# A change to a kernel

A Trainium2 kernel in raw Bass. Each change is traced through the code before it is run; then its result is given, and at the end why.

## The inputs

From the reference program:

~~~python
D_MODEL = 1024
BATCH = 1
SEQ = 256
DEPTH = 1
CHUNK = 64
N_MIXERS = 3
PLE_DIM = 256
D_FF = 4 * D_MODEL
NORM_EPS = 1e-6
SSM_GROUP = 16
SSM_GROUPS = D_MODEL // SSM_GROUP
SSM_STATE = 64
DT_MIN = 1e-3
DT_MAX = 1e-1
CONV_WIDTH = 3
FOX_HEAD_DIM = 64
FOX_HEADS = D_MODEL // FOX_HEAD_DIM
Q_BLOCK = 128
N_SSM_LAYERS = len(range(0, DEPTH, N_MIXERS))
N_CONV_LAYERS = len(range(1, DEPTH, N_MIXERS))
N_FOX_LAYERS = len(range(2, DEPTH, N_MIXERS))
DEPTH_2 = 2
GRID_W = 64
CTX_LEN = 256
HEAD_DIM = 64
BRANCH_WIDTH = D_MODEL // 2
FOURIER_GROUP_DIM = 64
FOURIER_GROUPS = BRANCH_WIDTH // FOURIER_GROUP_DIM
CONV_WIDTH_2 = BRANCH_WIDTH
CONV_KERNEL = 31
GQA_Q_HEADS = BRANCH_WIDTH // HEAD_DIM
GQA_GROUP = 4
GQA_KV_HEADS = GQA_Q_HEADS // GQA_GROUP
DIFF_QK_DIM = HEAD_DIM
DIFF_V_DIM = 2 * HEAD_DIM
DIFF_HEADS = BRANCH_WIDTH // DIFF_V_DIM
N_BRANCH = 4
FFN_HIDDEN = -(-8 * D_MODEL // (3 * 256)) * 256
ROPE_BASE = 10000.0
AXIS_ROT_DIM = HEAD_DIM // 2
EPS = 1e-6
def setup_inputs(seed=0):
    out = dict(first_inputs(seed))
    for name, value in second_inputs(seed + 1).items():
        if name != "x":
            out[name + "_2"] = value
    return out
def setup_inputs(seed=0):
    import zlib
    import numpy as np
    out = dict(_drawn_inputs(seed))
    spreads = {}
    factors = {'norm_ple': 8.0,
     'ssm_lam_re': 8.0,
     'ssm_lam_im': 2.874,
     'ssm_log_dt': 2.889,
     'ssm_b_re': 3.976,
     'ssm_b_im': 3.963,
     'ssm_c_re': 4.088,
     'ssm_c_im': 3.996,
     'norm_mix_2': 8.0,
     'conv_b_2': 8.0,
     'conv_ln_g_2': 8.0,
     'conv_ln_b_2': 8.0,
     'q_norm_2': 8.0,
     'k_norm_2': 8.0,
     'lam_q1_2': 4.267,
     'lam_k1_2': 3.067,
     'lam_q2_2': 3.862,
     'lam_k2_2': 5.504,
     'diff_norm_2': 8.0,
     'norm_ffn_2': 6.947,
     'final_norm_2': 2.908}
    for name, (base, spread) in spreads.items():
        noise = np.random.default_rng([zlib.crc32(name.encode()), seed]).standard_normal(out[name].shape)
        drawn = base * np.exp(spread * noise) if base else spread * noise
        out[name] = __import__('jax').numpy.asarray(drawn.astype(out[name].dtype))
    for name, factor in factors.items():
        out[name] = (out[name] * factor).astype(out[name].dtype)
    return out
~~~

## The kernel

This version passes the check below. Parts that the changes do not touch are left out, as marked.

~~~python
from contextlib import ExitStack
import numpy as np
import concourse.bass as bass
from concourse import mybir
F32 = mybir.dt.float32
F32R = mybir.dt.float32r
I32 = mybir.dt.int32
ALU = mybir.AluOpType
ACT = mybir.ActivationFunctionType
AX_X = mybir.AxisListType.X
P = 128
D = 1024
KD = D // P
SEQ = 256
CTX = 256
# ... lines 16 to 34 left out
RING = 4
SLOT = 2048
# ... lines 37 to 75 left out
def build(nc, A, out, spill):
    ctx = ExitStack()
    with ctx:
# ... lines 79 to 91 left out
        def sem(name):
            return ctx.enter_context(nc.semaphore(name))
# ... lines 94 to 101 left out
        x, x_at, _ = at("x", [P, KD, SEQ + CTX])
        raw, raw_at, _ = at("raw", [P, RING, SLOT])
# ... lines 104 to 111 left out
        gb = ctx.enter_context(nc.psum_tensor("gb", [P, 4, 512], F32))
        mb = ctx.enter_context(nc.psum_tensor("mb", [P, 4, 512], F32))
        def area(start, limit):
            o = [start]
            def take(name, shape, dt=F32):
                t, _, e = at(name, shape, dt, offset=o[0])
# ... lines 118 to 274 left out
        s_ac = sem("ada_group_copied")
# ... lines 276 to 399 left out
        glu = A["ssm_w_glu"][0]
# ... lines 401 to 404 left out
        def phase(*a, **k):
            phases.append(Phase(*a, **k))
            return phases[-1]
        p_glu = phase("glu", 8, 4, lambda it, j: cols(glu, it * 512 + (j // 2) * 256 + (0 if j % 2 else D)),
# ... lines 409 to 411 left out
        p_m2 = phase("mlp2", 16, 8,
                     lambda it, j: m2v[:, j % 4, :, bass.ds(it * 512 + (j // 4) * 256, 256)],
                     [KD] * 8, 256, units=4)
        p_pl = phase("ple", 8, 4, lambda it, j: cols(plw if j % 2 else plg, it * 512 + (j // 2) * 256),
                     [KD, 2, KD, 2], 256)
        L2 = []
        for l in range(LAYERS):
# ... lines 419 to 435 left out
            heads("zf", 2, COL["four"])
            heads("gkv", 1, COL["gkv"])
            heads("gq", 2, COL["gq"])
            branch(0)
            branch(2)
            heads("dq", 2, COL["dq"])
            heads("dk", 2, COL["dk"])
            heads("dv", 2, COL["dv"])
            branch(1)
            branch(3)
            q["wo"] = phase(f"out{l}", 4, 4, lambda it, j, wo=wo: cols(wo, it * 1024 + j * 256), [KD] * 4, 256)
            for half, (t0, nt, ns) in enumerate(((0, 12, (12,)), (12, 10, (8, 2)))):
                c0 = t0 * P
                for i, n in enumerate(ns):
                    q["f1", half, i] = phase(
                        f"ffn1_{l}{half}{i}", n, min(4, n),
                        lambda it, j, c0=c0, f1=f1, f3=f3: cols(f3 if j % 2 else f1, it * 512 + (c0 + (j // 2) * 256)),
                        [KD] * min(4, n), 256)
                    c0 += n * P
                q["f2", half] = phase(
                    f"ffn2_{l}{half}", 8, 4,
                    lambda it, j, t0=t0, nt=nt, f2v=f2v: f2v[:, t0:t0 + nt, bass.ds(it * 512 + j * P, P)],
                    [nt] * 4, P)
            L2.append(q)
        m0 = u0 = 0
        for p in phases:
            p.m0, p.u0, p.g = m0, u0, []
# ... lines 463 to 469 stand in the diff
        def ring_ada():
            ada_g.append(len(RINGSEQ))
            RINGSEQ.append(("ada", len(ada_g) - 1))
# ... lines 473 to 490 stand in the diff
            o = HOME.get(n, 0) if T == SEQ else 0
            return slice(o, o + T)
        def b0(l):
            return HOME["layer"] if l else 0
        def rawv(slot, kt, ncol=256):
            return raw[:, slot, 0:kt * ncol].rearrange("p (k n) -> p k n", k=kt)
        def half_shape(p, j):
            return (p.kts[j], P) if p.cols == 256 else (p.kts[j] // 2, p.cols)
        def raw_half(p, it, j, h):
            kt, n = half_shape(p, j)
            r = rawv(p.g[it * p.body + j] % RING, p.kts[j], p.cols)
            return r[:, :, h * P:h * P + P] if p.cols == 256 else r[:, h * kt:(h + 1) * kt, :]
        def split_half(t, p, j, h):
            kt, n = half_shape(p, j)
            o = h * (SLOT // 2)
            return t[:, (p.m0 + j) % 2, o:o + kt * n].rearrange("p (k n) -> p k n", k=kt)
        NVEC = 5 + 2 + 9
        TABLES_AT = 40
        def layer_T(l):
            return SEQ + CTX if l == 0 else SEQ
        def load(sp, g):
            if g == 0:
                sp.wait_ge(s_U, 1)
            if g >= RING:
                last = RINGSEQ[g - RING]
                if last[0] == "ada":
                    sp.wait_ge(ada_used, last[1] + 1)
# ... lines 518 to 540 left out
        for g in range(len(RINGSEQ)):
            landed_by.append((landed_by[g - RING] if g >= RING else 0) + (32 if in_two(g) else 16))
        def ring_landed(eng, g):
            eng.wait_ge(landed[g % RING], landed_by[g])
        def has_landed(eng, p, it, j):
            ring_landed(eng, p.g[it * p.body + j])
        ada_acc = [gb[:, 3, 0:256], mb[:, 2, 0:256], mb[:, 3, 0:256], mb[:, 2, 0:256]]
        ada_out = [gb[:, 3, 256:320], mb[:, 2, 256:320], mb[:, 3, 256:320], mb[:, 2, 320:384]]
        def ada_block(pe, n):
            i, (n0, n1) = next((i, g) for i, g in enumerate(GROUPS_ADA) if g[0] <= n < g[1])
            ring_landed(pe, ada_g[n])
            if n == n0 and i == 3:
                pe.wait_ge(s_mod, 2)
            W, b, o = rawv(ada_g[n] % RING, KD), n - n0, ada_acc[i]
            for k in range(KD):
                c = 32 * (k % 4)
                ins = nc.tensor.matmul(o[c:c + 32, :], sc[:, k, 30 - 2 * b:62 - 2 * b], W[:, k, :],
                                       start=(b == 0 and k < 4), stop=(n == n1 - 1 and k >= 4))
            ins.then_inc(ada_used, 1)
        def ada_copy(act, i):
            act.wait_ge(ada_used, GROUPS_ADA[i][1])
            act.wait_ge(s_at, i)
            nc.scalar.copy(adat[:, :], ada_acc[i]).then_inc(s_ac, 1)
        def ada_select(pe, i):
            pe.wait_ge(s_ac, i + 1)
            for b in range(2):
                ins = nc.tensor.matmul(ada_out[i][:, 32 * b:32 * b + 32], adat[:, b * P:b * P + P],
                                       const[:, C_SEL:C_END], start=True, stop=True)
            ins.then_inc(s_at, 1)
        def lag_view(i, b):
            return mb[:, 1 + 2 * i, 256 * b:256 * b + 256]
        v_bank = [mb[:, 0, :], mb[:, 1, :], mb[:, 2, :], mb[:, 0, :]]
# ... lines 573 to 581 stand in the diff
            a, h = FINAL[n]
            eng.wait_ge(s_on2, n + 1)
            hs = slice(512 * h, 512 * h + 512)
            eng.dma_start(out[0, a * P:(a + 1) * P, hs], onat[:, a, hs]).then_inc(s_out, 16)
        @block.sync
        def _(sp):
            sp.dma_start(const[:, 0:C_DFT], A["consts"][:, 0:C_DFT]).then_inc(s_const, 16)
            vec = [(0, "b_ada_2", 96), (96, "norm_mix", 8), (104, "norm_ffn", 8), (112, "norm_ple", 8),
                   (120, "norm_final", 8)]
            vec3 = [("norm_mix_2", 16), ("norm_ffn_2", 16), ("final_norm_2", 8), ("conv_b_2", 8),
                    ("conv_ln_g_2", 8), ("conv_ln_b_2", 8), ("c_2", 8), ("c_ctx_2", 8), ("diff_norm_2", 2)]
            def rows(name):
                a = A[name]
                if len(a.shape) == 2:
                    a = a.rearrange("l n -> (l n)")
                return a.rearrange("(r p) -> r p", p=P)
            sp.dma_start(lnat[:, 0, :], A["ssm_lam_re"][0].rearrange("(q g) p -> q (g p)", g=2)).then_inc(s_lnat, 16)
            sp.wait_ge(s_lnat, 16 * 3)
            xc = A["x"][0].rearrange("(c j) d -> j c d", j=CH)
            for ri, name in enumerate(("ssm_b_re", "ssm_b_im")):
                bn = A[name][0].rearrange("(q g) p h -> (g p) q h", g=2)
                for r in range(2):
                    sp.dma_start(Bn[:, ri, 16 * r:16 * r + 16, :], bn[:, 16 * r:16 * r + 16, :]).then_inc(s_Bn, 16)
            rowg = A["norm_mix"][0].rearrange("(q g h) -> g q h", g=2, h=GH)
            for g in range(2):
                sp.dma_start(gain[64 * g:64 * g + 64, :, :], rowg[g].partition_broadcast(64)).then_inc(s_Bn, 16)
            for j in range(CH):
                sp.dma_start(h32[:, CH - 1 - j, :], xc[j]).then_inc(s_h32[j // 2], 16)
# ... lines 610 to 654 left out
        def unit_view(p, j, T):
            return gb[:, 2 * unit(p, j)[0], 0:T]
        def tview(p, j, nt):
            b = 2 * unit(p, j)[0]
            return gb[:, b:b + 2, :].rearrange("p b (t n) -> p (b t) n", n=256)[:, 0:nt, :]
# ... lines 660 to 668 left out
        def gview(p, j, T):
            b = 2 * unit(p, j)[0]
            if T == 256 and p.units == 1:
                return gb[:, b, :].rearrange("p (b t) -> p b t", b=2)
            return gb[:, b:b + 2, 0:T]
# ... lines 674 to 692 left out
        def gemm_act(act, p, evac, before=None, tail=None, split_first=True):
# ... lines 694 to 726 left out
        NORMS = [(1, SEQ, True), (1, SEQ, True)]
# ... lines 728 to 745 left out
        def norm_act(act, n, src, ring, ready=None):
            kt, T, _ = NORMS[n]
# ... lines 748 to 785 left out
        def unused_products(n):
            for _ in range(n):
                nc.tensor.matmul(gb[:, 2, 0:2 * P], ones[:, :], ones[:, :].unsqueeze(1).to_broadcast([P, 2, P]),
# ... lines 789 to 797 left out
        def norm_sums_pe(pe, n, ring):
            kt, T, _ = NORMS[n]
# ... lines 800 to 857 left out
        def rms_dve(dve, T1, n, dg, count, eps):
            rms_head_dve(dve, T1, n, dg, count, eps)
            dve.wait_ge(s_rb, n + 1)
        def rms_head_dve(dve, T1, n, dg, count, eps):
            kt, T, _ = NORMS[n]
# ... lines 863 to 865 left out
            T1.add(nc.vector.tensor_scalar(rs[:, 0, 0:nt], total, 1.0 / count, eps, ALU.mult, ALU.add))
            T1.wait()
            ps = gb[:, 1, 448:464] if n in (0, 1, 5) else mb[:, nt - 1, 448:464]
# ... lines 869 to 871 left out
        def first_rms_dve(dve, T1):
# ... lines 873 to 882 left out
            inverse = gb[:, 1, 464:470]
            rsqrt_beside(T1, six[0], six[1], *(gb[:, 1, 448 + 8 * i:454 + 8 * i] for i in range(2)), last=inverse)
# ... lines 885 to 927 left out
        def operand_act(act, n, ring, shift=None):
            _, T, _ = NORMS[n]
# ... lines 930 to 939 left out
        def norm_dve(dve, T1, n, gain, ring, dg, shift=None):
            _, T, _ = NORMS[n]
# ... lines 942 to 983 left out
        ITEMS = []
        nsc = 0
        for l in range(LAYERS):
            for kind, nh in (("g", 8), ("d", 4)):
                for t in range(4 if l == 0 else 2):
                    keys = (0, SEQ + CTX) if t < 2 else (SEQ, SEQ + CTX)
                    for h in range(nh):
                        ITEMS.append((l, kind, t, h, keys, nsc))
# ... lines 992 to 999 left out
        def scores_pe(pe, c0, keys, two_):
# ... lines 1001 to 1003 left out
            o = [gb[:, (c0 + e) % 4, 0:k1 - k0] for e in range(2)]
# ... lines 1005 to 1024 left out
        def exponential(act, n, c):
# ... lines 1026 to 1028 left out
            nc.scalar.activation(probs[:, c % PROBS, 0:nk(n)], gb[:, c % 4, 0:nk(n)], ACT.Exp,
                                 bias=mx[:, 0, c % 8:c % 8 + 1], scale=1.0,
                                 accum_out=mx[:, 1, c % 8:c % 8 + 1]).then_inc(s_ex, 1)
        def row_maximum(dve, n, c):
# ... lines 1033 to 1035 left out
            nc.vector.tensor_reduce(mx[:, 0, c % 8:c % 8 + 1], gb[:, c % 4, 0:nk(n)], AX_X, ALU.max, negate=True)\
# ... lines 1037 to 1055 left out
        def grouped_pe(pe, l):
            mine = pairs(l)
            def outputs(n0, n1):
                _, _, t, h, (k0, k1), _ = ITEMS[n0]
# ... lines 1060 to 1071 left out
            for i in range(len(mine) + LAG + 1):
                if i < len(mine):
                    _, _, t, h, keys, c0 = ITEMS[mine[i][0]]
# ... lines 1075 to 1087 left out
        def grouped_act(act, l):
# ... lines 1089 to 1095 left out
            for i in range(len(mine) + LAG + 1):
# ... lines 1097 to 1102 left out
                if i >= LAG + 1:
                    n0 = mine[i - LAG - 1][0]
                    _, _, t, h, _, _ = ITEMS[n0]
# ... lines 1106 to 1108 left out
        def grouped_dve(dve, D1, l):
            mine = pairs(l)
            v = nc.vector
            for i in range(len(mine) + LAG + 2):
# ... lines 1113 to 1117 left out
                if i >= LAG + 2:
                    n0 = mine[i - LAG - 2][0]
                    _, _, t, h, _, _ = ITEMS[n0]
# ... lines 1121 to 1132 left out
        def diff_pe(pe, l):
            mine = items(l, "d")
            def outputs(n):
                _, _, t, h, (k0, k1), _ = ITEMS[n]
# ... lines 1137 to 1145 left out
            for i in range(len(mine) + 3):
                if i < len(mine):
                    _, _, t, h, keys, c0 = ITEMS[mine[i]]
# ... lines 1149 to 1163 left out
        def diff_act(act, l):
            mine = items(l, "d")
            for i in range(len(mine) + 3):
# ... lines 1167 to 1177 left out
                if i >= 3:
                    n = mine[i - 3]
                    _, _, t, h, _, _ = ITEMS[n]
# ... lines 1181 to 1248 left out
                for t in range(nt):
                    ts = slice(t * P, t * P + P)
                    for k in range(KD):
                        nc.tensor.matmul(g[:, t, :], xh[:, k, ts], H[:, k], start=(k == 0), stop=False)
                        nc.tensor.matmul(g[:, t, :], xl[:, k, ts], H[:, k], start=False, stop=False)
                        ins = nc.tensor.matmul(g[:, t, :], xh[:, k, ts], L[:, k], start=False, stop=(k == KD - 1))
                ins.then_inc(mm_done, 2)
        def all_drained(eng, p):
            u = p.u0 + p.n // p.units
            for b in range(2):
                n = (u + 1 - b) // 2
                if n:
                    eng.wait_ge(drained[b], n)
        def X2(n, T):
            return lambda j, k: (xh[:, k, home(n, T)], xl[:, k, home(n, T)])
        def XM(T):
            return lambda j, k: (brh[:, k, home("layer", T)], brl[:, k, home("layer", T)]) if k < 4 else X2("layer", T)(j, k)
        def XB(n, T, hi=brh, lo=brl, place="layer"):
            return lambda j, k: (hi[:, k, home(place, T)], lo[:, k, home(place, T)]) if j % 2 else X2(n, T)(j, k)
        def shift_of(l, c):
            return lambda k, i: mod[:, l, c + k, i:i + 1]
        def gain_of(l, c):
            return lambda k, i: msc[:, l, c, k, i:i + 1]
        def layer_pe(pe, l):
            q, T = L2[l], layer_T(l)
            nt = T // P
            n0 = 2 + 3 * l
# ... lines 1276 to 1283 stand in the diff
            heads_pe(pe, l, "zf", nt)
            def dft_tokens(s_):
                if s_ == 0:
                    pe.wait_ge(s_tab, 16)
                    pe.wait_ge(s_mod, 4)
                else:
                    pe.wait_ge(s_brh, 4 * (BRN[l][0] - nt // 2 + s_))
                    pe.wait_ge(s_brl, 4 * (BRN[l][0] - nt // 2 + s_))
                for f in range(4):
                    if s_ == 0 and f == 0:
                        wait_drained(pe, q["zf"], 0, 0, 1)
                    if s_ == 0 and f == 2:
                        all_drained(pe, q["zf"])
                    for g in range(2):
                        for par in range(2):
                            z = zf[:, 2 * s_ + par, f * P + 64 * g:f * P + 64 * g + 64]
                            c = g * SEQ + par * P
                            for ri in range(2):
                                t = C_DFT + (2 * par + ri) * P
                                ins = nc.tensor.matmul(mb[64 * ri:64 * ri + 64, f, c:c + P], z, const[:, t:t + P],
                                                       start=True, stop=True)
                ins.then_inc(s_d1, 1)
            def dft_groups(s_):
                pe.wait_ge(s_d1c, 2 * l + s_ + 1)
                for f in range(4):
                    for g in range(2):
                        ins = nc.tensor.matmul(mb[64 * g:64 * g + 64, f, 0:SEQ], const[:, C_DIM:C_DIM + 64],
                                               dft1[:, 2 * f + g, :], start=True, stop=True)
# ... lines 1312 to 1345 left out
        def final_transposes(it, j):
            p = L2[LAYERS - 1]["f2", 1]
            i = 4 * it + j
            for k in ([i - 1] if i else []) + ([KD - 1] if i == KD - 1 else []):
                wait_drained(nc.tensor, p, k // 4, k % 4, 1)
                for a in range(2):
                    dst = gb[:, 1, a * P:a * P + P] if k == KD - 1 else mb[:, 2 * a + k // 4, (k % 4) * P:(k % 4) * P + P]
# ... lines 1353 to 1360 left out
        def branch4(pe, l, b, before=None):
# ... lines 1362 to 1371 left out
        for l in range(LAYERS):
# ... lines 1373 to 1376 left out
            BRN.append(row)
# ... lines 1378 to 1394 left out
        def transposes_pe(pe, l, kind, i0, i1):
            if i0 == 0:
                pe.wait_ge(s_qn, 2 * l + (1 if kind == "g" else 2))
            for i in range(i0, i1):
                src, hi, lo, w, ntk, _ = tlist(l, kind)[i]
# ... lines 1400 to 1425 left out
        def ffn2_pe(pe, p, T, pairs, after=None):
# ... lines 1427 to 1448 left out
        def layer_act(act, l):
# ... lines 1450 to 1459 left out
            gemm_act(act, q["cv"], pair_tanh(act, q["cv"], T, th2),
                     lambda it, j: ada_copy(act, 3) if l == 0 and j == 3 else None)
# ... lines 1462 to 1531 left out
        def final_view(a, part):
            return (mb[:, 2 * a, :], mb[:, 2 * a + 1, 0:3 * P], gb[:, 1, a * P:a * P + P])[part]
# ... lines 1534 to 1576 left out
        def modulation_part(dve, D1, i):
            l, (n0, n1) = i // 2, GROUPS_ADA[i]
# ... lines 1579 to 1617 left out
        def layer_dve(dve, D1, l):
# ... lines 1619 to 1726 left out
            def taps(n):
                for _ in range(n):
# ... lines 1729 to 1753 left out
            for _ in head_norm(gkv, P, 4, qkg[:, l, 1, :], tmpk):
                pass
            for _ in rotate(gkv, P, tmpk):
# ... lines 1757 to 1761 left out
            def beside_0(pair):
                if pair == 3:
                    return
                for _ in range(HEAD_STEPS if pair < 2 else 99):
# ... lines 1766 to 1816 left out
            for _ in rotating:
# ... lines 1818 to 1820 left out
            for _ in rotate(dk, BW, tmpd):
# ... lines 1822 to 1864 left out
            for _ in range(2):
                next(merging)
            branch_dve(1, lambda pair: [next(merging, None) for _ in range(3)])
            for _ in merging:
# ... lines 1869 to 1927 left out
        def _(act):
# ... lines 1929 to 1962 left out
            nc.scalar.copy(x[:, :, 0:SEQ], gb[:, :, :].rearrange("p b (k t) -> p (b k) t", k=2)).then_inc(s_x1, 1)
# ... lines 1964 to 1971 left out
            def turn_lags(i):
                act.wait_ge(s_KT, i + 1)
                banks = ((mb[:, 1, :], mb[:, 3, :]), (gb[:, 1, :], gb[:, 2, :]))[i]
# ... lines 1975 to 1988 left out
            nc.scalar.copy(fac[:, :], gb[:, 3, 0:NCH]).then_inc(s_fac, 1)
            act.wait_ge(s_ct5, 1)
            act.wait_ge(s_vz, 3)
            nc.scalar.copy(Ct[:, 0, :, 0:GH], gb[:, 1, :].rearrange("p (q h) -> p q h", h=GH)).then_inc(s_Ctc, 1)
            nc.scalar.mul(Ct[:, 1, :, 0:GH], gb[:, 2, :].rearrange("p (q h) -> p q h", h=GH), -1.0).then_inc(s_Ctc, 1)
            act.wait_ge(s_vt, 1)
            nc.scalar.copy(vecs[:, :], gb[:, 1, 0:480]).then_inc(s_vc, 1)
            def silu_tanh():
                act.wait_ge(s_vc, 1)
                act.wait_ge(s_vz, 2)
                A1.add(nc.scalar.activation(sc[:, :, 30:31], vecs[:, V_C:V_C + 8].rearrange("p (k o) -> p k o", o=1),
                                            ACT.Tanh, scale=0.5))
                A1.add(nc.scalar.activation(sc[:, :, 31:32], vecs[:, V_CC:V_CC + 8].rearrange("p (k o) -> p k o", o=1),
                                            ACT.Tanh, scale=0.5))
                A1.wait()
                act.sem_inc(s_th, 1)
            def v_copy(r):
                act.wait_ge(s_w1u, 8 * (r + 1))
                nc.scalar.copy(V[:, :, :, 8 * r:8 * r + 8].rearrange("p c r q -> p q r c"),
                               v_bank[r].rearrange("p (q r c) -> p q r c", r=2, c=NCH)).then_inc(s_Vc, 1)
            for q in range(PAIRS):
                if q == 4:
                    silu_tanh()
                if q in (12, 20):
                    f_row_zero(2 + (q - 12) // 8)
                if q == 24:
                    turn_lags(0)
                act.wait_ge(s_w1t, q + 1)
                if q >= 4:
                    act.wait_ge(s_w1u, q - 3)
                nc.scalar.copy(w1[:, q % 4, :, :], turn_bank(q)[:, 0:256].rearrange("p (r m) -> p r m", r=2))\
                    .then_inc(s_w1, 1)
                if q % 8 == 0 and q:
                    v_copy(q // 8 - 1)
            v_copy(3)
            turn_lags(1)
            copy_lags(0)
            copy_lags(1)
            ada_copy(act, 0)
            def gelu_square(d):
                act.wait_ge(s_yv, d + 1)
                nc.scalar.activation(gl[:, d % 2, 1, :], y_view(d), ACT.Square).then_inc(s_y2, 1)
            def gelu_tanh(d):
                act.wait_ge(s_yw, d + 1)
                nc.scalar.activation(gl[:, d % 2, 2, :], gl[:, d % 2, 1, :], ACT.Tanh,
                                     scale=0.7978845608028654 * 0.044715).then_inc(s_yt, 1)
            def gelu_hi(d):
                act.wait_ge(s_yg, d + 1)
                nc.scalar.mul(xh[:, d, home("glu", SEQ)], gated_view(d), 0.5).then_inc(s_xh, 1)
            for d in range(KD):
                gelu_square(d)
                if d:
                    gelu_hi(d - 1)
                gelu_tanh(d)
                if d == 3:
                    act.wait_ge(s_E, 4)
                    act.wait_ge(s_S, 1)
                if 3 <= d < 7:
                    split_hi(act, (p_glu, 0, (d - 3) // 2), (d - 3) % 2)
            gelu_hi(KD - 1)
            def glu_operand(it, j):
                if j % 2 and it + j > 1:
                    operand_early_act(act, 0, 4 * it + j - 3, 4 * it + j - 1)
            def glu_tail():
                operand_early_act(act, 0, 6, 8)
                squares_act(act, 0, sqr)
            gemm_act(act, p_glu, pair_tanh(act, p_glu, SEQ), glu_operand, tail=glu_tail)
            act.dma_start(pnat[:, :, :], A["p"][0, 0].rearrange("(a p) d -> p a d", p=P)).then_inc(s_p, 16)
            def relu(it, j):
                wait_drained(act, p_m1, it, j, 1)
                nc.scalar.activation(two(pr, j % 2, SEQ), two(th, j % 2, SEQ), ACT.Square).then_inc(s_r, 1)
                act.wait_ge(s_r, 4 * it + (j + 1))
                nc.scalar.copy(hidh[:, slice(it * 8 + 2 * j, it * 8 + 2 * j + 2), :], two(pr, j % 2, SEQ)).then_inc(s_rq, 1)
            gemm_act(act, p_m1, relu)
            ada_copy(act, 1)
            def mlp_operand(it, j):
                u = 2 * it + j // 4
                if u and j % 4 == 2:
                    operand_early_act(act, 1, 2 * u - 2, 2 * u)
            def mlp_tail():
                operand_early_act(act, 1, 6, 8)
                squares_act(act, 1, sqr)
            gemm_act(act, p_m2, lambda it, j: None, mlp_operand, tail=mlp_tail)
            act.wait_ge(s_pn, 1)
            nc.scalar.copy(pth[:, :, :], gb[:, 3, :].rearrange("p (k t) -> p k t", k=2)).then_inc(s_ph, 1)
            act.dma_start(cxnat[:, :, :], A["ctx_2"][0].rearrange("(a p) d -> p a d", p=P)).then_inc(s_cx, 16)
            def context_copy(it, j):
                i = (4 * it + j - 3) // 2
                if 4 * it + j == 1:
                    ada_copy(act, 2)
                if 4 * it + j in (3, 5):
# ... lines 2080 to 2102 left out
        def _(pool):
# ... lines 2104 to 2196 left out
        def gemm_pe(pe, p, T, X, need=None, after=None, lead=(), mid=None):
# ... lines 2198 to 2210 left out
                        ins = products(gview(p, j, T)[:, b, :], split_half(wh, p, j, b), split_half(wl, p, j, b), k,
                                       XH, XL, k == 0 and (b == 0 or T > 256),
                                       k == kt - 1 and ((j, 1 - b) not in lead or b == 1 or T > 256))
                        if k == kt - 1:
                            ins.then_inc(mm_done, 1)
            def turn(it):
                for j in range(p.body):
                    m = p.m0 + j
                    kb = j % p.units
                    kt = p.kts[j]
                    if it == 0 and j == 0 and lead:
                        leading()
                    if kb == 0 and (it or (j, 0) not in lead):
                        wait_drained(pe, p, it, j)
                    g = gview(p, j, T)
                    for b in range(2):
                        if it == 0 and (j, b) in lead:
                            continue
                        pe.wait_ge(w_ready, it * (2 * p.body) + (2 * m + b + 1))
                        H, L = split_half(wh, p, j, b), split_half(wl, p, j, b)
                        for k in range(kt):
                            if need is not None and b == 0:
                                need(it, j, k)
                            XH, XL = X(j, kb * kt + k)
                            ins = products(g[:, b, :], H, L, k, XH, XL, kb == 0 and k == 0,
                                           kb == p.units - 1 and k == kt - 1)
                        ins.then_inc(mm_done, 1)
# ... lines 2238 to 2250 stand in the diff
            pe.wait_ge(s_const, 16)
            pe.wait_ge(s_ones, 1)
            pe.wait_ge(s_lnat, 16 * 3)
            for a in range(2):
                nc.tensor.transpose(mb[:, 1, 32 * a:32 * a + 32], lnat[:, a, :], ident[0:PAIRS, 0:PAIRS])
            pe.wait_ge(s_ldt, 1)
            nc.tensor.transpose(mb[:, 1, 64:96], lnat[:, 2, :], ident[0:PAIRS, 0:PAIRS]).then_inc(s_lt, 1)
            def warm(n, bank):
# ... lines 2259 to 2265 stand in the diff
                    ins = nc.tensor.transpose(gb[:, k // 2, (k % 2) * 256 + a * P:(k % 2) * 256 + a * P + P],
                                              xnat[:, a, k * P:k * P + P], ident)
            ins.then_inc(s_xt, 1)
            pe.wait_ge(s_lc, 1)
            pe.wait_ge(s_xg, CH)
            for g in range(GROUPS):
                ins = nc.tensor.transpose(mb[:, g // 16, (g % 16) * NCH:(g % 16) * NCH + NCH],
                                          xg[:, g, :, :], ident[0:NCH, 0:NCH])
            ins.then_inc(s_U, 1)
            pe.wait_ge(s_x1, 1)
            pe.wait_ge(s_small, 32)
            pe.wait_ge(s_chk, 1)
            for a in range(2):
                ins = nc.tensor.matmul(gb[:, 3, GH * a:GH * a + GH], const[:, REP:CHK], chk[:, a, :], start=True, stop=True)
            ins.then_inc(s_fp5, 1)
            pe.wait_ge(s_cnat, 16 * 8)
            pe.wait_ge(s_gn, 16 * 8)
            for ri in range(2):
                for r in range(4):
                    ins = nc.tensor.transpose(gb[:, 1 + ri, r * P:r * P + P], cnat[:, ri, r, :], ident)
            ins.then_inc(s_ct5, 1)
            pe.wait_ge(s_vnat, 16 * NVEC)
            pe.wait_ge(s_Ctc, 2)
            for a in range(4):
                ins = nc.tensor.transpose(gb[:, 1, a * P:a * P + P], vnat[:, a, :], ident)
            ins.then_inc(s_vt, 1)
            def w1_transposes(q):
# ... lines 2293 to 2314 left out
            halves = (lo_, hi_)
            def k_products(i):
                banks = ((mb[:, 1, :], mb[:, 3, :]), (gb[:, 1, :], gb[:, 2, :]))[i]
                for blk in range(4):
                    for ri in range(2):
                        for c in range(4):
                            q = 16 * i + 4 * blk + c
                            for b, rows in enumerate(halves):
                                ins = nc.tensor.matmul(banks[b][32 * c:32 * c + 32, P * blk:P * blk + P],
                                                       Ct[rows, ri, q, :],
                                                       Fg[q // 8][rows, q % 8, ri, :, :].rearrange("p j h -> p (j h)"),
                                                       start=(ri == 0), stop=(ri == 1))
                ins.then_inc(s_KT, 1)
            def skip_products():
                pe.wait_ge(s_KTc, 1)
                pe.wait_ge(s_sk, 1)
                for i in range(2):
                    for b in range(2):
                        nc.tensor.matmul(lag_view(i, b), ident[0:GH, :],
                                         Db[:, 2 * i:2 * i + 2].rearrange("p k (q b) h -> p b k q h", b=2)[:, b],
                                         start=(b == 0), stop=False)
            def k_back(i):
                pe.wait_ge(s_KTc, i + 1)
                pick = ident.rearrange("p (c h) -> p c h", h=32)[:, :, 0:GH]
                for blk in range(4):
                    for b in range(2):
                        o = 64 * blk
                        r, h = 2 * i + blk // 2, blk % 2
# ... lines 2343 to 2349 stand in the diff
                    if n == 0:
                        pe.wait_ge(s_sc, 1)
                    ada_block(pe, n)
                if q == 24:
                    pe.wait_ge(s_w1, 24)
                    pe.wait_ge(s_Vc, 2)
                    k_products(0)
                if q < PAIRS:
                    w1_transposes(q)
                if q:
                    v_products(q - 1)
            pe.wait_ge(s_w1, PAIRS)
            k_products(1)
# ... lines 2363 to 2369 stand in the diff
            def y_products(d):
                if d >= 2:
                    pe.wait_ge(s_yv, d - 1)
                if d % 2 == 0:
                    pe.wait_ge(s_E, d // 2 + 1)
                if d % 4 == 0:
                    pe.wait_ge(s_Kc, 4)
                    pe.wait_ge(s_T[d // 4], 16 * (CH - 1))
                o = [[mb[32 * c:32 * c + 32, 2 * (d % 2) + b, 0:P] for b in range(2)] for c in range(4)]
                for b in range(2):
                    for c in range(4):
                        g = 2 * (4 * d + c) + b
                        nc.tensor.matmul(o[c][b], U[:, g, :], toep[:, :, g, :], start=True, stop=False)
                if d == 0:
                    pe.wait_ge(s_S, 1)
                for ri in range(2):
                    for c in range(4):
                        q = 4 * d + c
                        for b, rows in enumerate(halves):
                            ins = nc.tensor.matmul(o[c][b], S[rows, :, ri, q], E[rows, q, ri, :, :],
                                                   start=False, stop=(ri == 1))
# ... lines 2391 to 2396 stand in the diff
                        pe.wait_ge(s_xl, 8 * n + k + 1)
                return need
# ... lines 2399 to 2405 stand in the diff
                        norm_sums_pe(pe, 0, sqr)
                    pe.wait_ge(s_xl, 8 + k + 1)
            def first_spread(it, j):
                if it == 0 and j == 1:
                    norm_spread_pe(pe, 0, diag)
            gemm_pe(pe, p_m1, SEQ, X2(0, SEQ), first_mlp, lead=THREE[0:2], mid=first_spread)
            def hidden(it, j, k):
                if k == 0:
                    pe.wait_ge(s_hl, 4 * (j % 4) + 4)
            gemm_pe(pe, p_m2, SEQ, lambda j, k: (hidh[:, k, :], hidl[:, k, :]), hidden,
                    selection(1, 1))
            def p_transposes():
                pe.wait_ge(s_p, 16)
                all_drained(pe, p_m2)
                for k in range(2):
                    for a in range(2):
                        ins = nc.tensor.transpose(gb[:, 3, k * 256 + a * P:k * 256 + a * P + P],
# ... lines 2423 to 2429 stand in the diff
                        if k == 6:
                            norm_sums_pe(pe, 1, sqr)
                        pe.wait_ge(s_xl, 16 + k + 1)
                    if j == 1 and k == 0:
                        pe.wait_ge(s_pl, 1)
            def context_transposes(i):
                if i == 1:
                    norm_spread_pe(pe, 1, diag)
                    ada_select(pe, 2)
                if i == 7:
                    pe.wait_ge(s_cxc, 2)
                    context_sums_pe(pe)
                if i not in (1, 3):
                    return
                c = (i - 1) // 2
                if c == 0:
                    pe.wait_ge(s_cx, 16)
                else:
                    pe.wait_ge(s_cxc, 1)
                for k in range(4):
                    for a in range(2):
                        o = (k % 2) * 256 + a * P
                        ins = nc.tensor.transpose(mb[:, k // 2, o:o + P],
                                                  cxnat[:, a, (4 * c + k) * P:(4 * c + k + 1) * P], ident)
                ins.then_inc(s_cxt, 1)
            gemm_pe(pe, p_pl, SEQ, lambda j, k: (pth[:, k, :], ptl[:, k, :]) if j % 2 else X2(1, SEQ)(j, k), operand_p,
                    context_transposes, THREE[0:2])
# ... lines 2457 to 2460 left out
        def _(dve):
# ... lines 2462 to 2552 left out
            def f_group(r):
# ... lines 2554 to 2560 left out
                pv = gb[:, 0, 0:16 * J].rearrange("p (r j q) -> p r j q", r=2, j=J)
# ... lines 2562 to 2564 left out
                for ri, op in ((0, ALU.subtract), (1, ALU.add)):
                    for q0, q1 in ((0, 3), (3, 6), (6, 8)):
                        n = q1 - q0
                        shape = [P, n, J, GH]
                        tmp = gb[:, 0, 16 * J:16 * J + n * J * GH].rearrange("p (q j h) -> p q j h", q=n, h=GH)
# ... lines 2570 to 2612 left out
                else:
                    u = tS[:, 2:2 + n, :, :]
                    D1.add(v.tensor_tensor(u, cur, ar, ALU.mult))
                    dve.wait_ge(s_dve, turned)
                    D1.add(v.tensor_tensor(nxt, nxt, t, ALU.add))
                    D1.wait()
                    D1.add(v.tensor_tensor(nxt, nxt, u, ALU.add))
                D1.wait()
            dve.wait_ge(s_Vc, 4)
            step(v.tensor_copy(Sg[:, :, 1], Vg[:, :, 0]))
            for i in range(1, 7):
                advance(Sg[:, :, i + 1], Sg[:, :, i], Vg[:, :, i], 0, G4)
            advance(Sg[:, 1:G4, 0], Sg[:, 0:G4 - 1, 7], Vg[:, 0:G4 - 1, 7], 0, G4 - 1)
            for g in range(2, G4):
                nxt = Sg[:, g:g + 1, 0]
                advance(nxt, Sg[:, g - 1:g, 0], nxt, 1, 1)
            dve.wait_ge(s_E, 3)
            n_c = (G4 - 1, 7, PAIRS)
            c0 = [Sg[:, 1:G4, 0, ri, :].unsqueeze(2).to_broadcast([P, *n_c]) for ri in range(2)]
            pa = [aP[:, 1:CH, ri, :].unsqueeze(1).to_broadcast([P, *n_c]) for ri in range(2)]
            L = [Sg[:, 1:G4, 1:8, ri, :] for ri in range(2)]
            t0, t1 = (a[:, 0:(G4 - 1) * 7 * PAIRS].rearrange("p (g n q) -> p g n q", g=G4 - 1, q=PAIRS)
                      for a in (w1[:, :, :, :].rearrange("p a r m -> p (a r m)"), tE))
            for ri, op in ((0, ALU.subtract), (1, ALU.add)):
                D1.add(v.tensor_tensor(t0, pa[0], c0[ri], ALU.mult))
                step(v.tensor_tensor(t1, pa[1], c0[1 - ri], ALU.mult))
                step(v.tensor_tensor(L[ri], L[ri], t0, ALU.add))
                step(v.tensor_tensor(L[ri], L[ri], t1, op))
            dve.sem_inc(s_S, 1)
            def turn_y(d):
                dve.wait_ge(s_Y, d + 1)
                if d == 1:
                    dve.wait_ge(s_ac, 1)
                v.transpose(y_view(d).rearrange("p (c j) -> p j c", j=CH),
                            mb[:, 2 * (d % 2):2 * (d % 2) + 2, 0:P].rearrange("p a (j h) -> p j a h", j=CH))\
                    .then_inc(s_yv, 1)
            def gelu_argument(d):
                dve.wait_ge(s_y2, d + 1)
                y, w = y_view(d), gl[:, d % 2, 1, :]
                v.scalar_tensor_tensor(w, w, 1.0 / 0.044715, y, ALU.add, ALU.mult).then_inc(s_yw, 1)
            def gelu_gate(d):
                dve.wait_ge(s_yt, d + 1)
                y, t, g = y_view(d), gl[:, d % 2, 2, :], gated_view(d)
                v.scalar_tensor_tensor(g, t, 1.0, y, ALU.add, ALU.mult).then_inc(s_yg, 1)
            def gelu_lo(d):
                dve.wait_ge(s_xh, d + 1)
                v.scalar_tensor_tensor(xl[:, d, home("glu", SEQ)], gated_view(d), 0.5,
                                       xh[:, d, home("glu", SEQ)].bitcast(F32),
                                       ALU.mult, ALU.subtract).then_inc(s_xl, 1)
            for d in range(KD + 1):
                if d < KD:
                    turn_y(d)
                if d < 2:
                    e_half(3, d)
                if d:
                    gelu_gate(d - 1)
                if d < KD:
                    gelu_argument(d)
                if d:
                    gelu_lo(d - 1)
            def gated_residual(p, T, more=None, following=None):
                trips = p.n // p.body
                def turn(it):
# ... lines 2676 to 2740 left out
            v.tensor_tensor(ptl[:, :, :], gb[:, 3, :].rearrange("p (k t) -> p k t", k=2), pth[:, :, :].bitcast(F32),
# ... lines 2742 to 2753 left out
            rsqrt_beside(D1, rs[:, 0, 0:2], rs[:, 1, 0:2], gb[:, 3, 448:450], gb[:, 3, 456:458], last=rs[:, 2, 0:2])
# ... lines 2755 to 2772 left out
def kernel(**inputs):
# ... lines 2774 to 2777 left out
    for name in _INS + ["consts"]:
        a = np.ascontiguousarray(shape_constants() if name == "consts" else inputs[name])
        arrays[f"in_{name}"] = a
        A[name] = nc.dram_tensor(f"in_{name}", a.shape, mybir.dt.from_np(a.dtype), kind="ExternalInput").ap()
# ... lines 2782 to 2786 left out
~~~

## The check

Each version is built for the chip and then run in the instruction-level simulator with its race detector on. The run must end, and the outputs must be finite and agree with the reference within bounds. A version can fail by a data race, a semaphore race, a deadlock, NaN or inf, wrong values, a read of memory that it has not written, or a refusal by the build. The simulator fills memory that was never written with NaN and refuses most reads of bytes that still belong to an earlier tile. The race detector takes semaphore waits and drains, with what follows from them, as order. Queue order serves between TensorE's matmuls and transposes, except in the row-tile case below; on another engine it does not order a compute instruction's write after an earlier compute instruction's read, whatever the distance. It also counts as data races, when nothing orders them, two engines on one PSUM bank and 32-partition quadrant, reads included; two matmuls from different row tiles of one tiling mode into one bank and quadrant; and two Pool instructions in which different Q7 cores both read or both write the same 16 partitions, the cores being counted from each operand's start partition. A wait on an engine's compute instruction covers its earlier compute instructions. Most reads of SBUF or PSUM bytes last written under another tensor's name are refused, padding included.

## Change 1, to the kernel above

~~~diff
--- before.py
+++ after.py
@@ -463,7 +463,7 @@
             m0 += p.n
             u0 += p.n // p.units
         ADA = 24
-        GROUPS_ADA = ((0, 12), (12, 24), (24, 40), (40, 48))
+        GROUPS_ADA = ((0, 13), (13, 24), (24, 40), (40, 48))
         FIRST_ADA = GROUPS_ADA[0][1]
         RINGSEQ = [("ada", n) for n in range(FIRST_ADA)]
         ada_after, ada_tail, ada_g = {}, {}, list(range(FIRST_ADA))
@@ -473,18 +473,16 @@
             return len(ada_g) - 1
         INLINE = [(name, i) for name, n in (("mlp1", 16), ("mlp2", 16)) for i in range(1, n, 2)]
         INLINE += [(name, i) for name in ("mlp1", "mlp2") for i in (2, 6, 10, 14)]
+        INLINE += [("conv0", 0), ("conv0", 0), ("conv0", 1), ("conv0", 1), ("conv0", 2)]
+        TAIL = {"glu": 2, "mlp2": 1, "ple": 3}
         previous = None
         for p in phases:
             for i in range(p.n):
                 p.g.append(len(RINGSEQ))
                 RINGSEQ.append(("w", p, i))
-                if i == 1 and previous in ada_tail:
-                    ada_tail[previous].append(ring_ada())
-                if (p.name, i) in INLINE:
-                    ada_after[p.name, i] = ring_ada()
+                ada_after[p.name, i] = [ring_ada() for _ in range(INLINE.count((p.name, i)))]
             previous = p.name
-            if previous in ("glu", "mlp2", "ple"):
-                ada_tail[previous] = [ring_ada() for _ in range(3)]
+            ada_tail[previous] = [ring_ada() for _ in range(TAIL.get(previous, 0))]
         assert len(ada_g) == 2 * ADA
         HOME = {0: SEQ, 1: 40, 7: 40, "layer": 40}
         def home(n, T):
@@ -573,9 +571,9 @@
         def turn_bank(q):
             return (gb[:, 2, :], mb[:, 3, :], gb[:, 1, :])[q % 3] if q < 24 else gb[:, 1 + q % 2, :]
         def y_view(d):
-            return gb[:, 1 + 2 * (d % 2), 0:SEQ]
+            return gb[:, 1 + d % 2, 0:SEQ]
         def gated_view(d):
-            return gb[:, 1 + 2 * (d % 2), SEQ:2 * SEQ]
+            return gb[:, 1 + d % 2, SEQ:2 * SEQ]
         block = ctx.enter_context(nc.Block())
         FINAL = [(a, h) for a in range(2) for h in range(2)]
         def final_store(eng, n):
@@ -1276,8 +1274,6 @@
             if l:
                 norm_pe(pe, n0, sqr2, dg2)
             def last_modulation(i):
-                if l == 0 and i == 1:
-                    ada_block(pe, ada_tail["ple"][3])
                 if l == 0 and i == 3:
                     ada_select(pe, 3)
             gemm_pe(pe, q["cv"], T, X2(n0, T), first_use(pe, s_xl, op0[n0]), last_modulation, THREE)
@@ -2238,13 +2234,13 @@
                         if mid is not None and b == 0:
                             mid(it, j)
                     i = it * p.body + j
-                    if (p.name, i) in ada_after:
-                        ada_block(pe, ada_after[p.name, i])
+                    for n in ada_after[p.name, i]:
+                        ada_block(pe, n)
                     if after is not None:
                         after(i)
             for it in range(p.n // p.body):
                 turn(it)
-            for n in ada_tail.get(p.name, ())[0:3]:
+            for n in ada_tail[p.name]:
                 ada_block(pe, n)
         @block.tensor
         def _(pe):
@@ -2259,7 +2255,7 @@
                 for _ in range(n):
                     nc.tensor.matmul(gb[:, bank, :], ones[:, :], ones[:, :].unsqueeze(1).to_broadcast([P, 4, P]),
                                      start=True, stop=True)
-            warm(32, 3)
+            warm(5, 3)
             pe.wait_ge(s_xnat, 16)
             for k in range(KD):
                 for a in range(2):
@@ -2343,7 +2339,7 @@
                         ins = nc.tensor.matmul(lag_view(i, b)[:, o:o + 64], KT[:, r, b, P * h:P * h + P], pick,
                                                start=False, stop=(blk == 3 and b == 1))
                 ins.then_inc(s_K, 1)
-            BEFORE = {8: (0,), 16: (1,), 24: (2,)}
+            BEFORE = {12: (0,), 20: (1,), 28: (2,)}
             pe.wait_ge(s_Uc, 1)
             for q in range(PAIRS + 1):
                 for n in BEFORE.get(q, ()):
@@ -2363,7 +2359,7 @@
             skip_products()
             k_back(0)
             k_back(1)
-            for n in range(3, FIRST_ADA):
+            for n in range(3, 6):
                 ada_block(pe, n)
             pe.wait_ge(s_T0, 16 * (CH - 1))
             pe.wait_ge(s_Vc, 4)
@@ -2391,6 +2387,8 @@
                 ins.then_inc(s_Y, 1)
             for d in range(KD):
                 y_products(d)
+                if 6 + d < FIRST_ADA:
+                    ada_block(pe, 6 + d)
             def operand(n):
                 def need(it, j, k):
                     if j == 0 and it == 0:
@@ -2399,7 +2397,6 @@
             def selection(group, at):
                 return lambda i: ada_select(pe, group) if i == at else None
             gemm_pe(pe, p_glu, SEQ, X2("glu", SEQ), operand(0), selection(0, 0))
-            ada_block(pe, ada_tail["glu"][3])
             def first_mlp(it, j, k):
                 if it == 0 and j == 0:
                     if k == 6:
@@ -2423,7 +2420,6 @@
                                                   pnat[:, a, k * P:k * P + P], ident)
                 ins.then_inc(s_pn, 1)
             p_transposes()
-            ada_block(pe, ada_tail["mlp2"][3])
             def operand_p(it, j, k):
                 if it == 0:
                     if j == 0:
~~~

### Trace

1. Hunks in order.
 - `GROUPS_ADA`: group 0 becomes blocks 0..12 and group 1 blocks 13..23. `FIRST_ADA` becomes 13.
 - `INLINE`/`TAIL`: five blocks attach to `conv0`. Tails become glu 2, mlp2 1, ple 3, and `ada_after` now holds lists.
 - `y_view`/`gated_view`: odd `d` moves from `gb` bank 3 to `gb` bank 2.
 - `layer_pe`: the `ada_tail["ple"][3]` call goes.
 - `gemm_pe`: loops over the lists of `ada_after` and `ada_tail`.
 - `warm(32, 3)` becomes `warm(5, 3)` on `gb` bank 3.
 - `BEFORE`: blocks 0, 1, 2 move to q = 12, 20, 28.
 - Blocks 3..5 (formerly 3..11) run after `k_back(1)`.
 - The `y_products` loop gains `ada_block(pe, 6 + d)` while `6 + d < 13`, so d = 0..6 run blocks 6..12.
 - Two separate tail calls, for glu and mlp2, go.

2. Do the block counts close? First 13, glu tail 2 (13, 14), mlp1 12 (15..26), mlp2 12 (27..38), mlp2 tail 1 (39), ple tail 3 (40..42), conv0 5 (43..47). The sum is 48, which meets `assert len(ada_g) == 2 * ADA`, provided the phase in the left-out lines is named `conv0`. Each block is issued once on the PE, in the ring's order. The selector slice `30 - 2 * b` for b = 12 starts at 6; group 2 already reaches b = 15 with start 0. This closes.

3. Does the new ring order starve `conv0`? The order is w0, 43, 44, w1, 45, 46, w2, 47, w3 with `RING = 4`. w1 takes the slot of block 42, which the ple tail consumes earlier on the PE. w2 takes the slot of block 44, consumed after i = 0. Block 47 completes after i = 2, before `ada_select(pe, 3)` at i = 3. The contents of `THREE` are left out; if its leading halves stay within units 0 and 1, nothing is needed too early. No fault shows here.

4. Group boundaries later on. Group 1 ends at block 23 (mlp1, i = 11), before `ada_copy(act, 1)`, which follows `gemm_act(act, p_m1, relu)`. Group 2 ends at block 39, in the mlp2 tail, and `ada_copy(act, 2)` comes in ple at index 1. Group 3 starts at 40 in the ple tail, in `mb` bank 2. `context_transposes` writes `mb[:, k // 2, ...]`, which is banks 0 and 1. These close.

5. Does moving the odd `y_view` to bank 2 collide? Before `turn_y(1)` there is `dve.wait_ge(s_Y, d + 1)`, so the PE has passed `k_back(1)`, whose `pe.wait_ge(s_KTc, i + 1)` asks for both turned lag sets. Bank 2's `k_products(1)` writes are therefore past. At the other end, the glu gemm's use of bank 2 comes after the need `operand(0)`, which waits on `s_xl`; `gelu_lo(7)` increments that after it has read `gated_view(7)`. The move frees bank 3 for group 0's accumulator `gb[:, 3, 0:256]`, which is now live during the y loop. The placement is consistent.

6. Who waits for group 0's end? `ada_copy` holds `act.wait_ge(ada_used, GROUPS_ADA[i][1])`, which for i = 0 is now `ada_used >= 13`. The only increment is `ins.then_inc(ada_used, 1)`, one per `ada_block`. On ACT the call `ada_copy(act, 0)` stands after `copy_lags(1)` and before `for d in range(KD): gelu_square(d)`, and no hunk moves it. So ACT reaches no `gelu_square` until 13 blocks are done. Question: can the PE reach block 12 without ACT?

7. PE by hand. After the q loop three blocks are done (n = 0, 1, 2), so `ada_used` is 3. Blocks 3, 4, 5 make it 6.
 - d = 0: `y_products(0)`, then block 6, `ada_used` 7.
 - d = 1: no wait on `s_yv`, since `if d >= 2` fails; block 7, `ada_used` 8.
 - d = 2: `pe.wait_ge(s_yv, 1)`, met by `turn_y(0)`; block 8, `ada_used` 9.
 - d = 3: `pe.wait_ge(s_yv, 2)`, which needs `turn_y(1)`.
 - Block 12 would need d = 6, that is `s_yv >= 5`.

8. DVE by hand. Trip d = 0 runs `turn_y(0)` (so `s_yv` = 1), `e_half(3, 0)`, then `gelu_argument(0)` with `dve.wait_ge(s_y2, 1)`. `s_y2` comes from `gelu_square(0)` on ACT, which stands behind `ada_copy(act, 0)`. DVE stops there. Even past it, `turn_y(1)` holds `if d == 1: dve.wait_ge(s_ac, 1)`, unchanged, and `s_ac` is incremented by that same `ada_copy`. Either wait alone closes the cycle.

9. The cycle in numbers: ACT waits for `ada_used >= 13` at value 9. The PE waits for `s_yv >= 2` at value 1. DVE waits for `s_y2 >= 1` at value 0. Could another route lift one of them? The printed `s_yv` increment is in `turn_y`, the printed `s_y2` increment in `gelu_square`, and `ada_block` is PE work in program order behind `y_products(3)`. The Trainium skill's architecture page says that the engines run independent streams and synchronize only through semaphores, so nothing skips a pending wait. In the version before, all 12 blocks of group 0 ran before `y_products(0)`, so `ada_used >= 12` was met without DVE's `turn_y`. The cycle is real and depends on no timing.

10. Remaining places. Does `warm(5, 3)` remove an ordering? It only drops matmuls into bank 3; the waits around it stay. Are blocks at q = 12, 20, 28 early enough for loads? Loads 0..3 fill four slots without a consumer. A load at g >= 4 whose slot last held an ada block waits on `ada_used`, and SP's order around it is left out; the PE's first consumption at q = 12 needs only `s_sc` and slot 0. Both are quiet on the printed lines. The list form of `ada_after` is set for every phase index, so the lookups have keys.

11. Weighing. The bank move and the counts are sound on the printed lines. The certain fault is the three-engine cycle at the start of the y loop: PE at `y_products(3)`, DVE at `gelu_argument(0)`, ACT at `ada_copy(act, 0)`. It is met on every schedule, before the glu gemm and before any output. The forecast is a run that stops making progress there.

Verdict before the run: it deadlocks (chance of passing: 3 in 100).

### Result

The version deadlocked.

~~~text
DeadlockException: Deadlock detected!
simulate(): machine quiescent with 53 timeline(s) still parked — deadlock:
  core 0 I-18929: parked on SemWait { wait: SyncWait { sync_type: semaphore, id: 167, ant_name: Some("y_squared"), wait_mode: sem_ge_imm, wait_value: Some(1), wait_reg: None }, receive_overhead_ns: 7 }
  core 0 I-226: parked on SemWait { wait: SyncWait { sync_type: semaphore, id: 130, ant_name: Some("ada_block_used"), wait_mode: sem_ge_imm, wait_value: Some(10), wait_reg: None }, receive_overhead_ns: 0 }
  core 0 I-3727: parked on SemWait { wait: SyncWait { sync_type: semaphore, id: 133, ant_name: Some("weights_hi_ready"), wait_mode: sem_ge_imm, wait_value: Some(1), wait_reg: None }, receive_overhead_ns: 35 }
[cut]
~~~

## Trying a fix

Steps 6 to 9 found this fault. `y_squared` >= 1 is DVE's wait in `gelu_argument(0)`. `ada_block_used` >= 10 is likely SP's reload of block 9's slot, not ACT's wait for 13; it agrees with nine used blocks. `weights_hi_ready` >= 1 likely awaits ACT's later split.

~~~diff
--- before.py
+++ after.py
@@ -2021,5 +2021,4 @@
             copy_lags(0)
             copy_lags(1)
-            ada_copy(act, 0)
             def gelu_square(d):
                 act.wait_ge(s_yv, d + 1)
@@ -2042,4 +2041,5 @@
                 if 3 <= d < 7:
                     split_hi(act, (p_glu, 0, (d - 3) // 2), (d - 3) % 2)
+            ada_copy(act, 0)
             gelu_hi(KD - 1)
             def glu_operand(it, j):
@@ -2638,6 +2638,4 @@
             def turn_y(d):
                 dve.wait_ge(s_Y, d + 1)
-                if d == 1:
-                    dve.wait_ge(s_ac, 1)
                 v.transpose(y_view(d).rearrange("p (c j) -> p j c", j=CH),
                             mb[:, 2 * (d % 2):2 * (d % 2) + 2, 0:P].rearrange("p a (j h) -> p j a h", j=CH))\
~~~

ACT now serves every `gelu_square` before it waits for 13 blocks, and block 12 needs only `s_yv` >= 5. The copy still precedes the `s_ac` wait of `ada_select(pe, 0)`. DVE needs no `s_ac` wait, since both y views have left bank 3. The weight splits at d = 3 and 5 need blocks 9 and 10, which are reachable. The risk is the left-out order of the `s_T` transfers against the ring loads, and hidden users of banks 2 and 3. Chance of passing: 80 in 100.

The patched version passed the check.

The run confirms that moving `ada_copy(act, 0)` and dropping DVE's `s_ac` wait together end the deadlock; neither was run alone, nor was the patched version run on a chip. It cures the cycle and keeps the spread blocks, giving up only the copy's early place on ACT. The order of the `s_T` transfers was a guess at left-out lines. "both y views have left bank 3" is false: the even view was in bank 1. "needs only `s_yv` >= 5" omits `s_E` >= 4, the wait on `s_T[1]` that the PE meets at d = 4, and the landing of block 12 in its ring slot.

## Why change 1 failed

The rule is in the code's waits: an engine may not wait for a count if the producer needs that engine's later work, directly or through other engines, to reach it. In the passing kernel before the change, all 12 blocks of group 0 ran before `y_products(0)`. The Trainium skill's page on hangs lists unsatisfiable semaphore waits as a cause, so a chip would hang too (not run).

The trace in hindsight. The verdict was right; steps 6 to 9 decided it and hold. Step 8's "Either wait alone closes the cycle" agrees with a repair at both places. Step 5 is looser than it sounds: the printed need waits for `8 * n + k + 1`, so the first glu product waits only for `s_xl >= 1`; its close for bank 2 also rests on `unit`, which is left out. Step 3 rests on `THREE` and step 2 on the name `conv0`, both left out. The patched version keeps the bank move and the block placement and passed, so those doubts end for the simulator.

To carry over. When producer work is moved into a loop that is paced by other engines, recheck each wait on its full count: find whether the waiting engine must first do something that the loop needs, and whether an old guard wait closes the same circle.
